# A change to a kernel

A Trainium2 kernel in Tile for eight cores. Each change is traced through the code before it is run; then its result is given, and at the end why.

## The inputs

From the reference program:

~~~python
D_MODEL = 2048
BATCH = 1
SEQ = 256
DEPTH = 1
D_MIX = D_MODEL
A_WIDTH = D_MIX // 2
A_HEADS = 8
A_HEAD_DIM = A_WIDTH // A_HEADS
IDX_HEADS = 16
IDX_DIM = 64
TOPK_MAX = 256
Q_BLOCK = 64
B_WIDTH = D_MIX - A_WIDTH
B_HEADS = 4
B_KEY_WIDTH = B_WIDTH // 2
B_DK = B_KEY_WIDTH // B_HEADS
B_DV = B_WIDTH // B_HEADS
GATE_RANK = 16
GATE_TEMP = 16.0
CHUNK = 64
NUM_BUCKETS = 32
MAX_DISTANCE = 128
EPS = 1e-6
IN_WIDTHS = (A_WIDTH, A_WIDTH, A_WIDTH, A_WIDTH,
             IDX_HEADS * IDX_DIM, IDX_DIM, IDX_HEADS,
             B_KEY_WIDTH, B_KEY_WIDTH, B_WIDTH, B_WIDTH,
             GATE_RANK)
IN_COLS = sum(IN_WIDTHS)
kernel_name = "hymba_dsa_gla_adaln_trunk"
_drawn_inputs = setup_float32
def setup_float32(seed: int = 0) -> dict:
    key = jax.random.key(0)
    ks = jax.random.split(key, 12)
    f32 = jnp.float32
    nrm = lambda k, shape, s: jax.random.normal(k, shape, f32) * s
    return {
        "x": nrm(ks[0], (BATCH, SEQ, D_MODEL), 1.0),
        "c": nrm(ks[1], (BATCH, D_MODEL), 1.0),
        "w_ada": nrm(ks[2], (DEPTH, D_MODEL, 3 * D_MODEL), 0.5 * D_MODEL ** -0.5),
        "b_ada": nrm(ks[3], (DEPTH, 3 * D_MODEL), 0.02),
        "norm_g": 1.0 + nrm(ks[4], (DEPTH, D_MODEL), 0.02),
        "w_in": nrm(ks[5], (DEPTH, D_MODEL, IN_COLS), D_MODEL ** -0.5),
        "w_alpha_up": nrm(ks[6], (DEPTH, GATE_RANK, B_KEY_WIDTH), GATE_RANK ** -0.5),
        "b_alpha": nrm(ks[7], (DEPTH, B_KEY_WIDTH), 0.02),
        "gla_g": 1.0 + nrm(ks[8], (DEPTH, B_DV), 0.02),
        "w_out": nrm(ks[9], (DEPTH, D_MIX, D_MODEL), D_MIX ** -0.5),
        "rel_bias": nrm(ks[10], (NUM_BUCKETS, A_HEADS), 0.5),
        "final_g": 1.0 + nrm(ks[11], (D_MODEL,), 0.02),
    }
def setup_float32(seed=0):
    import zlib
    import numpy as np
    out = dict(_drawn_inputs(seed))
    spreads = {}
    factors = {'b_ada': 3.811,
     'norm_g': 7.565,
     'b_alpha': 30.617,
     'gla_g': 33.376,
     'rel_bias': 3.618,
     'final_g': 8.644}
    for name, (base, spread) in spreads.items():
        noise = np.random.default_rng([zlib.crc32(name.encode()), seed]).standard_normal(out[name].shape)
        drawn = base * np.exp(spread * noise) if base else spread * noise
        out[name] = __import__('jax').numpy.asarray(drawn.astype(out[name].dtype))
    for name, factor in factors.items():
        out[name] = (out[name] * factor).astype(out[name].dtype)
    return out
def setup_inputs():
    return {k: jnp.asarray(v).astype(jnp.bfloat16) for k, v in setup_float32(0).items()}
~~~

## The kernel

This version passes the check below. Lines that stand in the diff are not repeated here, as marked.

~~~python
import math
import numpy as np
from concourse import bass, mybir
from concourse import libnrt as L
BF = mybir.dt.bfloat16
F32 = mybir.dt.float32
SYNC = mybir.DependencyInfo(mybir.DependencyClass.Sync, mybir.DependencyReason.DATA)
ACT = mybir.ActivationFunctionType
OP = mybir.AluOpType
AX = mybir.AxisListType
GROUPS = [list(range(8))]
EIGHT = ("core_a", "core_b", "hbm")
NEG = -(2.0 ** 100)
TAKEN = -(2.0 ** 127)
CLAMP = 16.0 * 80.0
def input_shard_spec():
    return {
        "w_alpha_up": (None, None, ("core_a", "core_b")),
        "b_alpha": (None, ("core_a", "core_b")),
        "gla_g": (None, "hbm"),
        "w_out": (None, None, EIGHT),
        "rel_bias": (None, EIGHT),
        "final_g": (EIGHT,),
    }
def bucket_bounds():
    d = np.arange(256)
    df = np.maximum(d, 1).astype(np.float32)
    large = 16 + (np.log(df / np.float32(16)) / np.float32(math.log(8.0)) * np.float32(16)).astype(np.int32)
    large = np.minimum(large, 31)
    return np.where(d < 16, d, large)
def onehot_table():
    b = bucket_bounds()
    t = np.zeros((33, 384), np.float32)
    for j in range(383):
        d = 255 - j
        if d >= 0:
            t[b[d], j] = 1.0
        else:
            t[32, j] = 1.0
    return t
def selection_table():
    t = np.zeros((128, 32), np.float32)
    for p in range(128):
        t[p, p % 32] = 1.0
    return t
def head_table():
    t = np.zeros((16, 16), np.float32)
# ... lines 48 to 57 stand in the diff
    return t
def peer(arm, r):
    phys = L.logical_to_physical_core_id(arm.logical - arm.logical % 8 + r, arm.node_id_4)
    pa = L.PhysicalAddress.from_phys(phys, node_id=arm.node_id_4)
    return dict(pid=pa.pnc, routing_id=pa.rid, dma_engine_mask=L.get_dma_mask_from_physical(arm.pa.phys, phys))
def arrivals(arm, r):
    phys = L.logical_to_physical_core_id(arm.logical - arm.logical % 8 + r, arm.node_id_4)
    return L.get_dma_mask_from_physical(phys, arm.pa.phys).bit_count()
def kernel(tc, ins, outs):
    nc = tc.nc
    with (
        tc.sbuf_pool(name="sb", bufs=1) as sb,
        tc.tile_pool(name="ps", bufs=8, space=bass.MemoryType.PSUM) as ps,
        tc.tile_pool(name="dr", bufs=1, space=bass.MemoryType.DRAM) as dr,
    ):
        body(tc, nc, ins, outs[0], sb, ps, dr)
def body(tc, nc, ins, out, sb, ps, dr):
    pid = nc.sync.partition_id()
    pid_pe = nc.tensor.partition_id()
    pid_ve = nc.vector.partition_id()
    par = pid % 2
    pair = pid // 2
    PE, DVE, ACTE, POOL, SP = (nc.tensor, nc.vector, nc.scalar, nc.gpsimd, nc.sync)
# ... lines 81 to 86 stand in the diff
        return ps.tile([128, 512], F32, name=name, tag="b")
    def bank16(name):
        return ps.tile([128, 1024], BF, name=name, tag="b")
    def tile(name, shape, dt=F32):
        return sb.tile(shape, dt, name=name)
    modc = tile("modc", [128, 4])
    modall = tile("modall", [128, 8, 4])
    zst = tile("zst", [128, 8, 2, 2, 16])
    zq = tile("zq", [128, 4, 64])
    zbst = tile("zbst", [128, 2, 256])
    zrx = tile("zrx", [128, 2, 256])
    wsl = tile("wsl", [128, 2, 112], BF)
    ws = tile("ws", [128, 8, 224], BF)
    xst = tile("xst", [128, 2, 256])
    qk = tile("qk", [128, 2, 256])
    vst = tile("vst", [128, 2, 256], BF)
    vv = tile("vv", [128, 2, 2, 128], BF)
    yst = tile("yst", [128, 2, 256], BF)
    gg = tile("gg", [128, 2, 256], BF)
    msk = tile("msk", [32, 256], BF)
    mall = tile("mall", [128, 2, 256], BF)
    ssrow = tile("ssrow", [1, 256])
    ssall = tile("ssall", [2, 256])
    mixb = tile("mixb", [128, 256], BF)
    mixball = tile("mixball", [128, 8, 256], BF)
    mixa = tile("mixa", [128, 2, 128], BF)
    mixaall = [tile(f"mixaall{t}", [128, 8, 128], BF) for t in range(2)]
    zall = [tile(f"zall{t}", [128, 8, 256], BF) for t in range(2)]
    zssall = [tile(f"zssall{t}", [128, 8]) for t in range(2)]
    shared = [t[:] for t in (modall, ws, zq, zrx, qk, vv, gg, mall, ssall, mixball, *mixaall, *zall, *zssall)]
    E = mybir.EngineType
    with (
        tc.manual_schedule(engines={E.PE, E.DVE, E.Activation, E.Pool, E.SP}),
        tc.collective(replica_groups=GROUPS, shared_outs=shared, sems=15) as cc,
    ):
        (S_WS, S_MOD, S_Z, S_ZB, S_X, S_V, S_Y, S_M, S_SS, S_MB, S_MA0, S_MA1, S_O0, S_O1, LOC) = cc.sems
        sent = {r: 0 for r in range(8)}
        LINC = POOL.remote_dma_broadcast_local_sem_inc
        def bcast(dst, src, sem, **pat):
            for r in range(8):
                sent[r] += LINC
            return cc.remote_dma_broadcast_einops(dst, src, remote_sem=sem, local_sem=LOC, **pat)
        def exchange(sem, bufs, sends):
            for arm in tc.SwitchCoreId([E.Pool], n=128):
                me = arm.logical % 8
                n = 0
                for r, dst, src in sends(me):
                    to = peer(arm, r)
                    cc.remote_dma(dst, src, remote_sem=sem, local_sem=LOC, **to)
                    n += to["dma_engine_mask"].bit_count()
                if arm.logical < 8:
                    sent[me] += n
                total = sum(arrivals(arm, s) for s in range(8) for r, _, _ in sends(s) if r == me)
                if total:
                    cc.wait_inc(sem, total, acquire=bufs)
        flow = []
        def paced(inst, depth=3):
            if len(flow) >= depth:
                tc.add_manual_dep(inst.ins, flow[-depth], SYNC, reason="bounded number of loads in flight")
            flow.append(inst.ins.name)
        x_sb = tile("x_sb", [128, 2, 2048], BF)
        x_v = ins["x"][0].rearrange("(t p) d -> p t d", p=128)
        ACTE.dma_start(out=x_sb[:, 0, :], in_=x_v[:, 0, :])
        ACTE.dma_start(out=x_sb[:, 1, :], in_=x_v[:, 1, :])
        ACTE.preload_act_table_set("natural_log_exp_and_others")
        crow = tile("crow", [16, 128], BF)
# ... lines 153 to 160 stand in the diff
        onehot = tile("onehot", [33, 384], BF)
        relb = tile("relb", [32, 1], BF)
        for kk in range(0, 16, 4):
            for j in range(2):
                paced(SP.dma_start(out=wss[:, kk:kk + 4, j, :],
                                   in_=w_ada[:, kk:kk + 4, bass.ds(pid * 256 + 2048 * j, 256)]), 5)
            if kk == 0:
                SP.dma_start(out=brow[:], in_=ins["b_ada"].rearrange("o (j c) -> o j c", j=3)[:, :, bass.ds(pid * 256, 256)])
                SP.dma_start(out=gcol[:], in_=ins["norm_g"][0].rearrange("(k p) -> p k", p=128)[:, bass.ds(pid * 2, 2)])
            if kk == 4:
                SP.dma_start(out=relb[:], in_=ins["rel_bias"][:, :])
                SP.dma_start(out=onehot[:], in_=onehot_d[:, :])
        ones = tile("ones", [128, 128], BF)
        DVE.memset(ones[:], 1.0)
        ones32 = tile("ones32", [128, 128])
        DVE.memset(ones32[:], 1.0)
        meanw = tile("meanw", [2, 128])
        DVE.memset(meanw[:], 1.0 / 256.0)
        eps = tile("eps", [128, 1])
        DVE.memset(eps[:], 1e-6)
        qbias = tile("qbias", [128, 1])
        DVE.memset(qbias[:], -0.5 * math.log(128.0))
        DVE.memset(wsl[:, :, 80:96], 0.0)
# ... lines 184 to 195 stand in the diff
            POOL.memset(zssall[t][:], 0.0)
# ... lines 197 to 208 stand in the diff
        DVE.tensor_scalar(csig[:], csig[:], 1.0, None, OP.add)
        DVE.reciprocal(csig[:], csig[:])
        cact_r = tile("cact_r", [16, 128], BF)
        DVE.tensor_tensor(cact_r[:], csig[:], crow[:], OP.mult)
        sq = tile("sq", [128, 2048], BF)
        ssx = tile("ssx", [128, 2])
        rsx = tile("rsx", [128, 2])
        rdg = tile("rdg", [128, 2, 128])
        rbc = tile("rbc", [128, 2, 128])
        uT = tile("uT", [128, 16, 256])
        cT = tile("cT", [128, 16], BF)
        pts = {}
        prb = [None, None]
        def transposes(t):
            for h in range(2):
                pt = pts[t, h] = bank16(f"pxt{t}{h}")
                for k in range(8):
                    kk = 8 * h + k
                    PE.transpose(pt[:, 128 * k:128 * (k + 1)], x_sb[:, t, 128 * kk:128 * (kk + 1)], ident[:])
        def rstd(t):
            ACTE.activation(sq[:], x_sb[:, t, :], ACT.Square, accum_out=ssx[:, t:t + 1])
            ACTE.activation(rsx[:, t:t + 1], ssx[:, t:t + 1], ACT.Ln, scale=1.0 / 2048, bias=eps[:, 0:1])
            ACTE.activation(rsx[:, t:t + 1], rsx[:, t:t + 1], ACT.Exp, scale=-0.5)
        def spread(t):
            DVE.tensor_scalar(rdg[:, t, :], ident32[:], rsx[:, t:t + 1], None, OP.mult)
            prb[t] = bank(f"prb{t}")
            PE.matmul(prb[t][:, 0:128], lhsT=ones32[:], rhs=rdg[:, t, :], start=True, stop=True)
        def spread_copy(t):
            DVE.tensor_copy(out=rbc[:, t, :], in_=prb[t][:, 0:128])
        def scaled(t, h):
            DVE.tensor_tensor(uT[:, 8 * h:8 * h + 8, 128 * t:128 * (t + 1)],
                              pts[t, h][:].rearrange("p (k c) -> p k c", k=8),
                              rbc[:, t, :].unsqueeze(1).to_broadcast([128, 8, 128]), OP.mult)
        transposes(0)
        rstd(0)
        rstd(1)
        pcg = bank16("pcg")
        PE.transpose(pcg[:, 0:16], cact_r[:], ident[0:16, 0:16])
        DVE.tensor_copy(out=cT[:], in_=pcg[:, 0:16])
        spread(0)
        transposes(1)
        spread_copy(0)
        scaled(0, 0)
        spread(1)
        scaled(0, 1)
        spread_copy(1)
        scaled(1, 0)
        scaled(1, 1)
        POOL.tensor_copy(out=relw[0:32, :], in_=relb[:].to_broadcast([32, 128]))
        pmod = bank("pmod")
        warm = bank("warm")
        for k in range(16):
            for j in range(2):
                for h in range(2):
                    c = 2 * j + h
                    PE.matmul(pmod[:, c:c + 1], lhsT=wss[:, k, j, 128 * h:128 * (h + 1)], rhs=cT[:, k:k + 1],
                              start=(k == 0 and c == 0), stop=(k == 15 and c == 3))
            if k == 0:
                for j in range(2):
# ... lines 268 to 280 stand in the diff
        gates = {"mod": made}
        def after(inst, gate):
            tc.add_manual_dep(inst.ins, gates[gate].ins.name, SYNC, reason="leave the queues to the exchange")
        held = SP.dma_start(out=wz[:, 8:12, :], in_=w_in[:, 8:12, bass.ds(wz_off, 256)])
        after(held, "mod")
        paced(held)
        load(wz, w_in, wz_off, (12,))
        wv_off = pair * 256 + par * 4176 + 2048
        load(wv, w_in, wv_off)
        bd = dr.tile([128, 384], BF, name="bd")
        hsel = tile("hsel", [16, 16])
        SP.dma_start(out=hsel[:], in_=head_d[:, :])
        sel = tile("sel", [128, 32])
        SP.dma_start(out=sel[:], in_=sel_d[:, :])
# ... lines 295 to 300 stand in the diff
        SP.dma_start(out=glag[:], in_=ins["gla_g"].rearrange("o p -> p o"))
        xscale = tile("xscale", [128, 1])
        SP.dma_start(out=xscale[:], in_=scale_d[bass.ds(par, 1), :].rearrange("o p -> p o"))
        walpha = tile("walpha", [16, 128], BF)
        SP.dma_start(out=walpha[:], in_=ins["w_alpha_up"][0])
        hT = tile("hT", [128, 16, 256], BF)
        for k in range(16):
            a1 = modall[:, k // 2, k % 2:k % 2 + 1]
            b1 = modall[:, k // 2, 2 + k % 2:3 + k % 2]
            if k in (1, 6, 10, 13):
                POOL.tensor_scalar(hT[:, k, :], uT[:, k, :], a1, b1, OP.mult, OP.add)
            elif k in (2, 5, 8, 12, 15):
                ACTE.activation(hT[:, k, :], uT[:, k, :], ACT.Identity, bias=b1, scale=a1)
            else:
                DVE.tensor_scalar(hT[:, k, :], uT[:, k, :], a1, b1, OP.mult, OP.add)
        def columns(ps_of, w, js, ks):
            for k in ks:
                for j in js:
                    p, first, last = ps_of(j)
                    PE.matmul(p, lhsT=w[:, k, 128 * j:128 * (j + 1)], rhs=hT[:, k, :],
                              start=(k == 0 and first), stop=(k == 15 and last))
        pz = [bank("pz0"), bank("pz1")]
        columns(lambda j: (pz[j][:, 0:256], True, True), wz, (0, 1), range(16))
        def by_rank(a):
            return a.rearrange("p (t r q) -> p r t q", t=2, r=8)
        ACTE.copy(out=zst[:, :, 0], in_=by_rank(pz[0][:, 0:256]))
        gates["z"] = DVE.tensor_copy(out=zst[:, :, 1], in_=by_rank(pz[1][:, 0:256]))
        ACTE.copy(out=zbst[:, 0], in_=pz[0][:, 0:256])
        DVE.tensor_copy(out=zbst[:, 1], in_=pz[1][:, 0:256])
        def zq_sends(me):
            p, i = me // 2, me % 2
            return [(r, zq[:, p, :], zst[:, r].rearrange("p a b c -> p (a b c)")) for r in range(8)] if i == 0 else []
        def zb_sends(me):
            p, i = me // 2, me % 2
            return [(2 * (2 * (p % 2) + j) + e, zrx[:, p // 2], zbst[:, j])
                    for j in range(2) for e in range(2)] if i == 1 else []
        exchange(S_Z, [zq[:]], zq_sends)
        exchange(S_ZB, [zrx[:]], zb_sends)
        wx_off = pair * 256 + par * 1024
# ... lines 340 to 353 stand in the diff
        for k in (8, 12, 0, 4):
            paced(SP.dma_start(out=wo[:, k:k + 4, :], in_=wo_v[:, k:k + 4, :]))
        psm = bank("psm")
        for k in range(16):
            PE.matmul(psm[0:112, 0:256], lhsT=ws[:, k // 2, 112 * (k % 2):112 * (k % 2 + 1)], rhs=hT[:, k, :],
                      start=(k == 0), stop=(k == 15))
# ... lines 360 to 368 stand in the diff
            for k in ks:
# ... lines 370 to 409 stand in the diff
        for i in range(8):
# ... lines 411 to 442 stand in the diff
        POOL.tensor_tensor(qt[:], eq[:], zrx[:, 0], OP.mult)
        px = [bank("px0"), bank("px1")]
        columns(lambda j: (px[j][:, 0:256], True, True), wx, (0, 1), range(16))
        for j in range(2):
            ACTE.activation(xst[:, j, :], px[j][:, 0:256], ACT.Copy, scale=xscale[:, 0:1])
        def x_sends(me):
            p, i = me // 2, me % 2
            return [(2 * p + j, qk[:, i, :], xst[:, j, :]) for j in range(2)]
        exchange(S_X, [qk[:]], x_sends)
        pkt = bank16("pkt")
        for t in range(2):
            PE.transpose(pkt[:, 128 * t:128 * (t + 1)], kt[:, 128 * t:128 * (t + 1)], ident[:])
        pat = bank("pat")
        for t in range(2):
            s = slice(128 * t, 128 * (t + 1))
            PE.matmul(pat[:, s], lhsT=kt[:, s], rhs=qt[:, s], start=True, stop=True)
        ktT = tile("ktT", [128, 2, 128], BF)
        atf = tile("atf", [128, 2, 128], BF)
        ACTE.copy(out=ktT[:], in_=pkt[:, 0:256].rearrange("p (a b) -> p a b", a=2))
        ACTE.copy(out=atf[:], in_=pat[:, 0:256].rearrange("p (a b) -> p a b", a=2))
        atm = tile("atm", [128, 2, 128], BF)
        for t in range(2):
            POOL.affine_select(out=atm[:, t, :], in_=atf[:, t, :], pattern=[[1, 128]], compare_op=OP.is_ge, fill=0.0,
                               base=0, channel_multiplier=-1)
        POOL.memset(atm[0:64, :, 64:128], 0.0)
        inc = sum(bcast(mall[:, t, :], msk[16 * t:16 * (t + 1), :], S_M, repeat="R q s -> S (R q) s") for t in range(2))
        cc.wait_inc(S_M, inc, acquire=[mall[:]])
        py = [bank("py0"), bank("py1")]
        sge = tile("sge", [128, 2, 256])
        ycp = tile("ycp", [128, 2, 256])
        def silu(j):
            ACTE.activation(sge[:, j, :], py[j][:, 0:256], ACT.Exp, scale=-1.0)
            ACTE.activation(sge[:, j, :], sge[:, j, :], ACT.Ln, bias=1.0)
            ACTE.activation(sge[:, j, :], sge[:, j, :], ACT.Exp, scale=-1.0)
            ACTE.copy(out=ycp[:, j, :], in_=py[j][:, 0:256])
            POOL.tensor_tensor(yst[:, j, :], sge[:, j, :], ycp[:, j, :], OP.mult)
        y_of = lambda j: (py[j][:, 0:256], True, True)
        columns(y_of, wy, (0,), range(0, 4))
        pu = [bank("pu0"), bank("pu1")]
        uw = tile("uw", [128, 3, 128])
        for j in range(3):
            lo = 64 * (j % 2)
# ... lines 485 to 499 stand in the diff
            PE.matmul(po[:, s], lhsT=vv[:, 1, t, :], rhs=atm[:, t, :], start=(t == 0), stop=False)
        for j in (1, 2, 3):
            s = slice(64 * j, 64 * (j + 1))
            PE.matmul(po[:, s], lhsT=stm[:, j - 1, :], rhs=qt[:, s], start=False, stop=(j == 3))
        osq = tile("osq", [128, 256], BF)
        osb = tile("osb", [128, 256])
# ... lines 506 to 518 stand in the diff
        dg = tile("dg", [128, 2, 128], BF)
        pT = tile("pT", [128, 384], BF)
        lsl = [slice(0, 128), slice(128, 384)]
        plg = [bank("plg0"), bank("plg1")]
        for t in range(2):
            n = 128 * (t + 1)
# ... lines 525 to 542 stand in the diff
                PE.matmul(pgt[:, h:h + 1], lhsT=wg[:, k, 128 * h:128 * (h + 1)], rhs=cT[:, k:k + 1],
                          start=(k == 0 and h == 0), stop=False)
# ... lines 545 to 550 stand in the diff
        for t in range(2):
            DVE.reciprocal(sm[:, t:t + 1], sm[:, t:t + 1])
# ... lines 553 to 558 stand in the diff
            n = 128 * (t + 1)
            for b in range(t + 1):
                PE.matmul(ppt[t][:, 128 * b:128 * (b + 1)], lhsT=pr[:, 128 * (t + b):128 * (t + b + 1)], rhs=dg[:, t, :],
                          start=(b == 0), stop=(b == t))
            ACTE.copy(out=pT[:, lsl[t]], in_=ppt[t][:, 0:n])
# ... lines 564 to 583 stand in the diff
                          start=(b == 0), stop=(b == t))
            DVE.tensor_tensor(mixa[:, t, :], poa[t][:, 0:128], gg[:, 0, 128 * t:128 * (t + 1)], OP.mult)
            sem = (S_MA0, S_MA1)[t]
            cc.wait_inc(sem, bcast(mixaall[t][:], mixa[:, t, :], sem, repeat="R p f -> S p R f"), acquire=[mixaall[t][:]])
        for k in (8, 12, 0, 4):
            gate(k)
        pyo = [bank("pyo0"), bank("pyo1")]
        def wo_b(t):
            PE.matmul(pyo[t][:, 0:256], lhsT=ident[:], rhs=x_sb[:, t, bass.ds(pid_pe * 256, 256)], start=True, stop=False)
            for r in range(8):
                PE.matmul(pyo[t][:, 0:256], lhsT=mixball[:, r, 128 * t:128 * (t + 1)], rhs=wog[:, 8 + r, :],
                          start=False, stop=False)
        wo_b(0)
        wo_b(1)
        zsq = tile("zsq", [128, 256], BF)
        fs = tile("fs", [128, 2])
        res = tile("res", [128, 2, 2048], BF)
        out_v = out[0].rearrange("(t p) d -> p t d", p=128)
        for t in range(2):
            for r in range(8):
                PE.matmul(pyo[t][:, 0:256], lhsT=mixaall[t][:, r, :], rhs=wog[:, r, :], start=False, stop=(r == 7))
            ACTE.activation(zsq[:], pyo[t][:, 0:256], ACT.Square, accum_out=zssall[t][:, 0:1])
            DVE.tensor_tensor(zall[t][:, 0, :], pyo[t][:, 0:256], fgb[:], OP.mult)
            def o_sends(me):
                if me == 0:
                    return []
                return [(0, zall[t][:, me], zall[t][:, 0]), (0, zssall[t][:, me:me + 1], zssall[t][:, 0:1])]
            exchange((S_O0, S_O1)[t], [zall[t][:], zssall[t][:]], o_sends)
        for t in range(2):
            DVE.tensor_reduce(fs[:, t:t + 1], zssall[t][:], AX.X, OP.add)
            ACTE.activation(fs[:, t:t + 1], fs[:, t:t + 1], ACT.Ln, scale=1.0 / 2048, bias=eps[:, 0:1])
            ACTE.activation(fs[:, t:t + 1], fs[:, t:t + 1], ACT.Exp, scale=-0.5)
            DVE.tensor_scalar(res[:, t, :].rearrange("p (r c) -> p r c", r=8), zall[t][:], fs[:, t:t + 1], None, OP.mult)
            SP.dma_start(out=out_v[:, t, :], in_=res[:, t, :])
        for arm in tc.SwitchCoreId([E.Pool], n=128):
            cc.wait_inc(LOC, sent[arm.logical % 8], block_collective=True)
~~~

## The check

Each version is built for the chip and then run in the instruction-level simulator with its race detector on. The run must end, and the outputs must be finite and agree with the reference within bounds. A version can fail by a data race, a semaphore race, a deadlock, NaN or inf, wrong values, a read of memory that it has not written, or a refusal by the build. The simulator fills memory that was never written with NaN and refuses most reads of bytes that still belong to an earlier tile. Tile gives a tile its slot at its first write; tiles of one tag take their slots in the order in which the code first writes them, while other ready work may be reordered; a deadlock over slots is found when the kernel is built.

## Change 1, to the kernel above

~~~diff
--- before.py
+++ after.py
@@ -48,10 +48,16 @@
     for c in range(4):
         for e in range(2):
             for g in range(2):
-                t[4 * (2 * g + c // 2) + 2 * (c % 2) + e, 4 * c + 2 * e + g] = 1.0
+                t[4 * (2 * g + c // 2) + 2 * (c % 2) + e, 4 * c + 2 * g + e] = 1.0
     return t
 def causal_table():
     return np.where(np.arange(256)[None, :] <= np.arange(256)[:, None], 0.0, NEG).astype(np.float32)
+def decay_table():
+    tri = np.zeros((128, 128), np.float32)
+    for c in (0, 64):
+        tri[c:c + 64, c:c + 64] = -np.triu(np.ones((64, 64)))
+    mid, last = tri[:, [31, 95]], tri[:, [63, 127]]
+    return np.concatenate([tri - np.repeat(mid, 64, axis=1), last - mid, last, mid], axis=1)
 def core_scale_table():
     t = np.ones((2, 128), np.float32)
     t[0, :] = 128.0 ** -0.5
@@ -81,6 +87,7 @@
     onehot_d = nc.inline_tensor(onehot_table().astype(mybir.dt.np(BF)), name="onehot_tab")
     sel_d = nc.inline_tensor(selection_table(), name="sel_tab")
     head_d = nc.inline_tensor(head_table(), name="head_tab")
+    decay_d = nc.inline_tensor(decay_table(), name="decay_tab")
     scale_d = nc.inline_tensor(core_scale_table(), name="cscale_tab")
     causal_d = nc.inline_tensor(causal_table(), name="causal_tab")
     def bank(name):
@@ -153,8 +160,6 @@
         SP.dma_start(out=crow[:], in_=ins["c"][0].rearrange("(k p) -> k p", p=128))
         w_ada = ins["w_ada"][0].rearrange("(k p) c -> p k c", p=128)
         w_in = ins["w_in"][0].rearrange("(k p) c -> p k c", p=128)
-        SP.dma_start(out=wsl[:, :, 0:80], in_=w_in[:, bass.ds(pid * 2, 2), 5120:5200])
-        SP.dma_start(out=wsl[:, :, 96:112], in_=w_in[:, bass.ds(pid * 2, 2), 8272:8288])
         wss = tile("wss", [128, 16, 2, 256], BF)
         brow = tile("brow", [1, 3, 256], BF)
         gcol = tile("gcol", [128, 2], BF)
@@ -184,12 +189,6 @@
         ident = tile("ident", [128, 128], BF)
         POOL.affine_select(out=ident[:], in_=ones[:], pattern=[[-1, 128]], compare_op=OP.is_equal, fill=0.0,
                            base=0, channel_multiplier=1)
-        glaf = tile("glaf", [128, 128], BF)
-        POOL.affine_select(out=glaf[:], in_=ones[:], pattern=[[1, 128]], compare_op=OP.is_ge, fill=0.0,
-                           base=0, channel_multiplier=-1)
-        POOL.memset(glaf[0:64, 64:128], 0.0)
-        ntri = tile("ntri", [128, 128])
-        POOL.tensor_scalar(ntri[:], glaf[:], -1.0, None, OP.mult)
         relw = tile("relw", [33, 128], BF)
         POOL.memset(relw[:], NEG)
         for t in range(2):
@@ -197,12 +196,13 @@
             POOL.memset(zall[t][:], 0.0)
         ident32 = tile("ident32", [128, 128])
         DVE.tensor_copy(out=ident32[:], in_=ident[:])
-        cc.wait_inc(S_WS, bcast(ws[:], wsl[:].rearrange("p a c -> p (a c)"), S_WS, repeat="R p f -> S p R f"), acquire=[ws[:]])
         wz, wx, wv, wy, wg, wo = (tile(n, [128, 16, 256], BF) for n in ("wz", "wx", "wv", "wy", "wg", "wo"))
         def load(dst, src, off, ks=(0, 4, 8, 12)):
             for k in ks:
                 paced(SP.dma_start(out=dst[:, k:k + 4, :], in_=src[:, k:k + 4, bass.ds(off, 256)]))
         wz_off = pair * 256 + par * 1104 + 4096
+        SP.dma_start(out=wsl[:, :, 0:80], in_=w_in[:, bass.ds(pid * 2, 2), 5120:5200])
+        SP.dma_start(out=wsl[:, :, 96:112], in_=w_in[:, bass.ds(pid * 2, 2), 8272:8288])
         load(wz, w_in, wz_off, (0, 4))
         csig = tile("csig", [16, 128])
         ACTE.activation(csig[:], crow[:], ACT.Exp, scale=-1.0)
@@ -268,13 +268,14 @@
                     for h in range(2):
                         PE.matmul(pmod[:, 2 * j + h:2 * j + h + 1], lhsT=brow[0:1, j, 128 * h:128 * (h + 1)],
                                   rhs=ones[0:1, 0:1], start=False, stop=False)
-            if k in (11, 15):
-                for w in range(2):
+            if k in (7, 11, 15):
+                for w in range(3 if k < 15 else 2):
                     PE.matmul(warm[:], lhsT=wss[:, k, 0, 0:128], rhs=wss[:, k - w].rearrange("p a b -> p (a b)"),
                               start=True, stop=True)
         DVE.scalar_tensor_tensor(out=modc[:, 0:2], in0=pmod[:, 2:4], scalar=1.0, in1=gcol[:], op0=OP.add, op1=OP.mult)
         made = DVE.tensor_copy(out=modc[:, 2:4], in_=pmod[:, 0:2])
         cc.wait_inc(S_MOD, bcast(modall[:], modc[:], S_MOD, repeat="R p f -> S p R f"), acquire=[modall[:]])
+        cc.wait_inc(S_WS, bcast(ws[:], wsl[:].rearrange("p a c -> p (a c)"), S_WS, repeat="R p f -> S p R f"), acquire=[ws[:]])
         pb = bank("pb")
         PE.matmul(pb[:, 0:384], lhsT=relw[:], rhs=onehot[:], start=True, stop=True)
         brep = tile("brep", [128, 384], BF)
@@ -295,6 +296,8 @@
         causal = tile("causal", [32, 256])
         for t in range(2):
             SP.dma_start(out=causal[16 * t:16 * (t + 1), :], in_=causal_d[bass.ds(pid * 16 + 128 * t, 16), :])
+        ntri = tile("ntri", [128, 134])
+        SP.dma_start(out=ntri[:], in_=decay_d[:, :])
         barow = tile("barow", [1, 128], BF)
         SP.dma_start(out=barow[:], in_=ins["b_alpha"][:, :])
         glag = tile("glag", [128, 1], BF)
@@ -340,14 +343,13 @@
         held = SP.dma_start(out=wx[:, 0:4, :], in_=w_in[:, 0:4, bass.ds(wx_off, 256)])
         after(held, "z")
         paced(held)
-        ACTE.copy(out=brep[:], in_=pb[:, 0:384])
+        load(wx, w_in, wx_off, (4, 8, 12))
+        load(wy, w_in, pair * 256 + par * 4176 + 3072)
         SP.dma_start(out=bd[:], in_=brep[:])
-        load(wx, w_in, wx_off, (4, 8, 12))
+        load(wg, w_ada, pid * 256 + 4096)
         tb = tile("tb", [128, 256], BF)
         skew = bd[:].rearrange("p j -> (p j)")[127:127 + 383 * 128].rearrange("(p j) -> p j", j=383)
         SP.dma_start(out=tb[:], in_=skew[:, 0:256])
-        load(wy, w_in, pair * 256 + par * 4176 + 3072)
-        load(wg, w_ada, pid * 256 + 4096)
         fgrow = tile("fgrow", [1, 256], BF)
         SP.dma_start(out=fgrow[:], in_=ins["final_g"].rearrange("(o p) -> o p", o=1))
         wo_v = ins["w_out"][0].rearrange("(k p) c -> p k c", p=128)
@@ -360,9 +362,9 @@
         ikT = tile("ikT", [128, 256])
         iwq = tile("iwq", [16, 2, 16])
         baT = tile("baT", [16, 256], BF)
+        for e in range(2):
+            ACTE.copy(out=ikT[64 * e:64 * (e + 1), :], in_=psm[0:64, 0:256])
         DVE.tensor_copy(out=iwq[:].unsqueeze(2), in_=psm[64:80, 0:256].rearrange("h (t r q) -> h t r q", t=2, r=8)[:, :, bass.ds(pid_ve, 1), :])
-        ACTE.copy(out=ikT[0:64, :], in_=psm[0:64, 0:256])
-        DVE.tensor_copy(out=ikT[64:128, :], in_=psm[0:64, 0:256])
         ACTE.copy(out=baT[:], in_=psm[96:112, 0:256])
         pv = bank("pv")
         def v_proj(ks):
@@ -370,40 +372,42 @@
                 for t in range(2):
                     PE.matmul(pv[:, 256 * t:256 * (t + 1)], lhsT=hT[:, k, 128 * t:128 * (t + 1)], rhs=wv[:, k, :],
                               start=(k == 0 and t == 0), stop=(k == 15 and t == 1))
-        v_proj(range(0, 3))
+        v_proj(range(0, 2))
         piw = bank("piw")
         for c in range(4):
             PE.matmul(piw[32 * c:32 * (c + 1), 0:4], lhsT=iwq[:].rearrange("h t q -> h (t q)"), rhs=hsel[:, 4 * c:4 * (c + 1)],
                       start=True, stop=True)
-        selw = tile("selw", [128, 4, 32])
         iwp = tile("iwp", [128, 4])
         DVE.tensor_copy(out=iwp[:], in_=piw[:, 0:4])
-        DVE.tensor_tensor(selw[:], sel[:].unsqueeze(1).to_broadcast([128, 4, 32]),
-                          iwp[:].unsqueeze(2).to_broadcast([128, 4, 32]), OP.mult)
-        v_proj(range(3, 5))
         rl = tile("rl", [128, 4, 256])
+        acc = tile("acc", [128, 256])
         psc = [bank(f"psc{i}") for i in range(4)]
         for g in range(2):
             for e in range(2):
-                PE.matmul(psc[2 * e + g][:, 0:256], lhsT=zq[64 * e:64 * (e + 1), 2 * g:2 * g + 2, :].rearrange("p a b -> p (a b)"),
+                PE.matmul(psc[2 * g + e][:, 0:256], lhsT=zq[64 * e:64 * (e + 1), 2 * g:2 * g + 2, :].rearrange("p a b -> p (a b)"),
                           rhs=ikT[64 * e:64 * (e + 1), :], start=True, stop=True)
-        for g in range(2):
-            ACTE.activation(rl[:, g, :], psc[g][:, 0:256], ACT.Relu)
-            DVE.tensor_scalar(rl[:, 2 + g, :], psc[2 + g][:, 0:256], 0.0, None, OP.max)
+        DVE.tensor_scalar(acc[:], psc[0][:, 0:256], 0.0, iwp[:, 0:1], OP.max, OP.mult)
+        for i in range(1, 4):
+            ACTE.activation(rl[:, i, :], psc[i][:, 0:256], ACT.Relu)
+            DVE.scalar_tensor_tensor(out=acc[:], in0=rl[:, i, :], scalar=iwp[:, i:i + 1], in1=acc[:], op0=OP.mult, op1=OP.add)
+        v_proj(range(2, 4))
         ppre = bank("ppre")
         for t in range(2):
             s = slice(128 * t, 128 * (t + 1))
             PE.matmul(ppre[:, s], lhsT=baT[:, s], rhs=walpha[:], start=(t == 0), stop=False)
             PE.matmul(ppre[:, s], lhsT=ones[0:1, :], rhs=barow[:], start=False, stop=(t == 1))
+        v_proj(range(4, 7))
         psel = bank("psel")
-        for i in (0, 2, 1, 3):
-            PE.matmul(psel[0:32, 0:256], lhsT=selw[:, i, :], rhs=rl[:, i, :], start=(i == 0), stop=(i == 3))
+        PE.matmul(psel[0:32, 0:256], lhsT=sel[:], rhs=acc[:], start=True, stop=True)
         la = tile("la", [128, 256])
         lr = tile("lr", [128, 256])
+        lm = tile("lm", [128, 256])
         ACTE.activation(la[:], ppre[:, 0:256], ACT.Abs)
+        ACTE.activation(la[:], la[:], ACT.Exp, scale=-1.0)
         ACTE.activation(lr[:], ppre[:, 0:256], ACT.Relu, scale=-1.0)
-        ACTE.activation(la[:], la[:], ACT.Exp, scale=-1.0)
         ACTE.activation(la[:], la[:], ACT.Ln, bias=1.0)
+        POOL.tensor_tensor(lm[:], la[:], lr[:], OP.add)
+        ACTE.copy(out=brep[:], in_=pb[:, 0:384])
         work = tile("work", [32, 256])
         top = tile("top", [32, 8, 8])
         DVE.tensor_tensor(work[:], psel[0:32, 0:256], causal[:], OP.add)
@@ -411,32 +415,28 @@
             DVE.max(out=top[:, i, :], in_=work[:])
             DVE.match_replace(out=work[:], in_to_replace=top[:, i, :], in_values=work[:], imm_value=TAKEN)
         DVE.tensor_scalar(msk[:], work[:], TAKEN, NEG, OP.not_equal, OP.mult)
-        v_proj(range(5, 16))
+        v_proj(range(7, 13))
         pbc = bank("pbc")
         for t in range(2):
-            s = slice(128 * t, 128 * (t + 1))
-            PE.matmul(pbc[:, s], lhsT=lr[:, s], rhs=ntri[:], start=(t == 0), stop=False)
-            PE.matmul(pbc[:, s], lhsT=la[:, s], rhs=ntri[:], start=False, stop=(t == 1))
-        bc = tile("bc", [128, 4, 64])
+            PE.matmul(pbc[:, 134 * t:134 * (t + 1)], lhsT=lm[:, 128 * t:128 * (t + 1)], rhs=ntri[:], start=True, stop=True)
+        v_proj(range(13, 16))
+        bc = tile("bc", [128, 2, 134])
+        ACTE.copy(out=bc[:], in_=pbc[:, 0:268].rearrange("p (a b) -> p a b", a=2))
         ACTE.copy(out=vst[:], in_=pv[:].rearrange("p (j t) -> p j t", j=2))
-        ACTE.copy(out=bc[:], in_=pbc[:, 0:256].rearrange("p (a b) -> p a b", a=4))
         def v_sends(me):
             p, i = me // 2, me % 2
             return [(2 * p + j, vv[:, i, t, :], vst[:, t, 128 * j:128 * (j + 1)]) for j in range(2) for t in range(2)]
         exchange(S_V, [vv[:]], v_sends)
-        dd = tile("dd", [128, 4, 64])
-        POOL.tensor_tensor(dd[:], bc[:], bc[:, :, 31:32].to_broadcast([128, 4, 64]), OP.subtract)
-        POOL.tensor_scalar(dd[:], dd[:], CLAMP, -CLAMP, OP.min, OP.max)
-        wlm = tile("wlm", [128, 3, 4])
-        POOL.tensor_tensor(wlm[:, 0, :], bc[:, :, 63], bc[:, :, 31], OP.subtract)
-        POOL.tensor_copy(out=wlm[:, 1, :], in_=bc[:, :, 63])
-        POOL.tensor_copy(out=wlm[:, 2, :], in_=bc[:, :, 31])
+        dd = tile("dd", [128, 2, 128])
+        wlm = tile("wlm", [128, 3, 2, 2])
+        POOL.tensor_scalar(dd[:], bc[:, :, 0:128], CLAMP, -CLAMP, OP.min, OP.max)
+        ACTE.activation(wlm[:].rearrange("p w t c -> p t w c"), bc[:, :, 128:134].rearrange("p t (w c) -> p t w c", w=3), ACT.Exp, scale=1.0 / 16)
+        wl = wlm[:].rearrange("p w t c -> p w (t c)")
         ddf = dd[:].rearrange("p a b -> p (a b)")
         eq = tile("eq", [128, 256])
         ek = tile("ek", [128, 256])
         ACTE.activation(ek[:], ddf, ACT.Exp, scale=-1.0 / 16)
         ACTE.activation(eq[:], ddf, ACT.Exp, scale=1.0 / 16, bias=qbias[:, 0:1])
-        ACTE.activation(wlm[:], wlm[:], ACT.Exp, scale=1.0 / 16)
         qt = tile("qt", [128, 256], BF)
         kt = tile("kt", [128, 256], BF)
         POOL.tensor_tensor(kt[:], ek[:], zrx[:, 1], OP.mult)
@@ -485,15 +485,15 @@
             o = 64 * (j - j % 2)
             PE.matmul(pu[j % 2][:, o:o + 128], lhsT=ktT[lo:lo + 64, j // 2, :], rhs=vv[lo:lo + 64, 1, j // 2, :],
                       start=True, stop=True)
-            ACTE.activation(uw[:, j, :], pu[j % 2][:, o:o + 128], ACT.Copy, scale=wlm[:, 0, j:j + 1])
+            ACTE.activation(uw[:, j, :], pu[j % 2][:, o:o + 128], ACT.Copy, scale=wl[:, 0, j:j + 1])
         stm = tile("stm", [128, 3, 128], BF)
         for j in range(1, 3):
-            DVE.scalar_tensor_tensor(out=uw[:, j, :], in0=uw[:, j - 1, :], scalar=wlm[:, 1, j:j + 1],
+            DVE.scalar_tensor_tensor(out=uw[:, j, :], in0=uw[:, j - 1, :], scalar=wl[:, 1, j:j + 1],
                                      in1=uw[:, j, :], op0=OP.mult, op1=OP.add)
-        DVE.tensor_tensor(stm[:], uw[:], wlm[:, 2, 1:4].unsqueeze(2).to_broadcast([128, 3, 128]), OP.mult)
+        DVE.tensor_tensor(stm[:], uw[:], wl[:, 2, 1:4].unsqueeze(2).to_broadcast([128, 3, 128]), OP.mult)
         columns(y_of, wy, (0,), range(4, 16))
         silu(0)
-        columns(y_of, wy, (1,), range(0, 16))
+        columns(y_of, wy, (1,), range(0, 4))
         po = bank("po")
         for t in range(2):
             s = slice(128 * t, 128 * (t + 1))
@@ -506,13 +506,15 @@
         gcf = tile("gcf", [128, 1])
         ACTE.copy(out=gcf[:], in_=glag[:])
         ACTE.activation(osq[:], po[:, 0:256], ACT.Square)
-        silu(1)
-        def y_sends(me):
-            p, i = me // 2, me % 2
-            return [(2 * p + j, gg[:, i, :], yst[:, j, :]) for j in range(2)]
-        exchange(S_Y, [gg[:]], y_sends)
+        columns(y_of, wy, (1,), range(4, 8))
         pss = bank("pss")
         PE.matmul(pss[0:1, 0:256], lhsT=ones[:, 0:1], rhs=osq[:], start=True, stop=True)
+        ACTE.copy(out=ssrow[:], in_=pss[0:1, 0:256])
+        ACTE.activation(osb[:], po[:, 0:256], ACT.Copy, scale=gcf[:, 0:1])
+        def s_sends(me):
+            p, i = me // 2, me % 2
+            return [(2 * p + j, ssall[i:i + 1, :], ssrow[:]) for j in range(2)]
+        exchange(S_SS, [ssall[:]], s_sends)
         nmx = tile("nmx", [128, 2])
         sm = tile("sm", [128, 2])
         pr = tile("pr", [128, 384], BF)
@@ -525,18 +527,18 @@
             PE.matmul(plg[t][:, 0:n], lhsT=ident[:], rhs=tb[:, 256 - n:256], start=True, stop=False)
             PE.matmul(plg[t][:, 0:n], lhsT=qk[:, 0, 128 * t:128 * (t + 1)], rhs=qk[:, 1, 0:n], start=False, stop=False)
             PE.matmul(plg[t][:, 0:n], lhsT=ident[:], rhs=mall[:, t, 0:n], start=False, stop=True)
-        ACTE.copy(out=ssrow[:], in_=pss[0:1, 0:256])
-        ACTE.activation(osb[:], po[:, 0:256], ACT.Copy, scale=gcf[:, 0:1])
-        def s_sends(me):
-            p, i = me // 2, me % 2
-            return [(2 * p + j, ssall[i:i + 1, :], ssrow[:]) for j in range(2)]
-        exchange(S_SS, [ssall[:]], s_sends)
-        og = tile("og", [128, 256])
-        POOL.tensor_tensor(og[:], osb[:], gg[:, 1, :], OP.mult)
         for t in range(2):
             n = 128 * (t + 1)
             DVE.tensor_reduce(nmx[:, t:t + 1], plg[t][:, 0:n], AX.X, OP.max, negate=True)
             ACTE.activation(pr[:, lsl[t]], plg[t][:, 0:n], ACT.Exp, bias=nmx[:, t:t + 1], accum_out=sm[:, t:t + 1])
+        columns(y_of, wy, (1,), range(8, 16))
+        silu(1)
+        def y_sends(me):
+            p, i = me // 2, me % 2
+            return [(2 * p + j, gg[:, i, :], yst[:, j, :]) for j in range(2)]
+        exchange(S_Y, [gg[:]], y_sends)
+        og = tile("og", [128, 256])
+        POOL.tensor_tensor(og[:], osb[:], gg[:, 1, :], OP.mult)
         pgt = bank("pgt")
         for k in range(16):
             for h in range(2):
@@ -545,6 +547,11 @@
         for h in range(2):
             PE.matmul(pgt[:, h:h + 1], lhsT=brow[0:1, 2, 128 * h:128 * (h + 1)], rhs=ones[0:1, 0:1],
                       start=False, stop=(h == 1))
+        pms = bank("pms")
+        PE.matmul(pms[:, 0:256], lhsT=meanw[:], rhs=ssall[:], start=True, stop=True)
+        rr = tile("rr", [128, 256])
+        ACTE.activation(rr[:], pms[:, 0:256], ACT.Ln, bias=eps[:, 0:1])
+        ACTE.activation(rr[:], rr[:], ACT.Exp, scale=-0.5)
         gtc = tile("gtc", [128, 2])
         gdg = tile("gdg", [128, 2, 128], BF)
         ACTE.copy(out=gtc[:], in_=pgt[:, 0:2])
@@ -553,6 +560,8 @@
             DVE.tensor_scalar(dg[:, t, :], ident[:], sm[:, t:t + 1], None, OP.mult)
         for h in range(2):
             DVE.tensor_scalar(gdg[:, h, :], ident[:], gtc[:, h:h + 1], None, OP.mult)
+        DVE.tensor_tensor(mixb[:], og[:], rr[:], OP.mult)
+        cc.wait_inc(S_MB, bcast(mixball[:], mixb[:], S_MB, repeat="R p f -> S p R f"), acquire=[mixball[:]])
         ppt = [bank("ppt0"), bank("ppt1")]
         poa = [bank("poa0"), bank("poa1")]
         for t in range(2):
@@ -564,20 +573,13 @@
         pg = bank("pg")
         PE.matmul(pg[:, 0:256], lhsT=ones[:], rhs=gdg[:].rearrange("p a b -> p (a b)"), start=True, stop=False)
         PE.matmul(pg[:, 256:512], lhsT=ones[0:1, :], rhs=fgrow[:], start=False, stop=True)
-        pms = bank("pms")
-        PE.matmul(pms[:, 0:256], lhsT=meanw[:], rhs=ssall[:], start=True, stop=True)
-        rr = tile("rr", [128, 256])
         gbc = tile("gbc", [128, 256], BF)
         fgb = tile("fgb", [128, 256])
         wog = tile("wog", [128, 16, 256], BF)
-        ACTE.activation(rr[:], pms[:, 0:256], ACT.Ln, bias=eps[:, 0:1])
-        ACTE.activation(rr[:], rr[:], ACT.Exp, scale=-0.5)
         ACTE.copy(out=gbc[:], in_=pg[:, 0:256])
         ACTE.copy(out=fgb[:], in_=pg[:, 256:512])
         def gate(k):
             DVE.tensor_tensor(wog[:, k:k + 4, :], wo[:, k:k + 4, :], gbc[:].unsqueeze(1).to_broadcast([128, 4, 256]), OP.mult)
-        DVE.tensor_tensor(mixb[:], og[:], rr[:], OP.mult)
-        cc.wait_inc(S_MB, bcast(mixball[:], mixb[:], S_MB, repeat="R p f -> S p R f"), acquire=[mixball[:]])
         for t in range(2):
             for b in range(t + 1):
                 PE.matmul(poa[t][:, 0:128], lhsT=vv[:, 0, b, :], rhs=pT[:, 128 * (t + b):128 * (t + b + 1)],
~~~

### Trace

1. The hunks in order.
   - head_table: column becomes 4c+2g+e. A new decay_table is [128,134], with inline tensor decay_d.
   - wsl's two SP loads move after wz_off. glaf and the old ntri go. The S_WS broadcast moves behind the S_MOD one.
   - Warm matmuls are added at k=7, into bank warm.
   - ntri becomes [128,134] F32, loaded by SP.
   - The ACTE copy pb to brep leaves the wx block. The bd DMA now follows the wx and wy loads, and the tb read follows the wg load.
   - ikT is written by two ACTE copies. v_proj is cut at 2, 4, 7, 13.
   - selw goes; acc [128,256] is new, and psel becomes a single matmul.
   - lm is new. The brep copy reappears after it.
   - pbc is 268 columns wide, bc [128,2,134], wlm [128,3,2,2]; bc is copied before vst.
   - uw and stm read wl. wy columns for j=1 are split. The S_SS, S_Y and S_MB exchanges and pms/rr are reordered.

2. Does the head permutation still pair weight with score? Before, column 4c+2e+g went with `psc[2 * e + g]`. Now column 4c+2g+e goes with `psc[2 * g + e]`. At c=0, g=1, e=0 the row is 8 and the column 2, and psc[2] uses zq[0:64, 2:4]. At c=3, g=1, e=1 the row is 4·3+2+1=15 and the column 15. iwp[32c+q, i] is the weight of score i, and acc sums max(psc_i,0)·iwp_i for i=0..3. `sel` folds p%32, so psel is the same sum. rl[:,0] is unwritten, but the loop runs from 1 and never reads it. The pairing holds.

3. Are the new DVE operands legal? The tensor_scalar on psc[0] has one PSUM tensor and a [128,1] SBUF scalar. Each scalar_tensor_tensor reads rl and acc, both SBUF from partition 0. POOL's lm add reads la and lr, both SBUF. The Trainium skill (GPSIMD engine reference) bars that engine from PSUM, and no new POOL line names a PSUM tile. These are legal.

4. The decay arithmetic. tri holds -1 for row ≤ column in each 64 block. mid is columns 31 and 95, last is columns 63 and 127. The width is 128+2+2+2=134. Output columns 0:128 are cumulative minus mid, which is the old dd. 128:130 is last-mid (wlm 0), 130:132 last (wlm 1), 132:134 mid (wlm 2). The (t c) flattening gives chunk 2t+c, so wl[:,2,1:4] is chunks 1..3. Two `start=True` matmuls share the pbc bank on columns 0:134 and 134:268; 268·4=1072 bytes fit 2048. Does the second start damage the first half? The Trainium skill (PSUM) says first_mm clears bits, not data, and nothing accumulates afterwards. It closes.

5. S_WS. wsl is written by two SP loads and `DVE.memset(wsl[:, :, 80:96], 0.0)`, all ahead of the moved broadcast in the code. Its first reader, psm, comes after the wait that acquires ws. The loads cover 0:80 and 96:112 of 112 columns, so all bytes have writers.

6. Warm at k=7: w=0..2 reads wss[:,7], [:,6], [:,5], rows loaded by the kk=4 trip. At k=15, w=0,1 read 15 and 14. warm itself is never read. No trouble.

7. brep, whose writer moved. The tile is made with `brep = tile("brep", [128, 384], BF)` right after the pb matmul, and the next printed line is `gates = {"mod": made}`. In the old code the order was `ACTE.copy(out=brep[:], in_=pb[:, 0:384])`, then `SP.dma_start(out=bd[:], in_=brep[:])`. In the new code the wx block holds `load(wx, w_in, wx_off, (4, 8, 12))`, `load(wy, ...)`, `SP.dma_start(out=bd[:], in_=brep[:])`, and no copy. The copy now stands after `POOL.tensor_tensor(lm[:], ...)`, which is past the psm matmuls, the index scores and psel.

8. Could the copy still count as the DMA's producer? Both lines are at body level, in no deferred function, so the DMA is traced first. Dependencies come from the access history in trace order. At the DMA, brep has no earlier write, so there is no read-after-write edge. The later copy can only be ordered after the DMA, as a write after a read. No add_manual_dep names brep. Is there another writer? The omitted ranges coincide with the ranges of the diff hunks, whose text is printed; none contains a write to brep besides the copy. The DMA therefore reads 128·384 bf16 elements, 768 bytes per partition, that nobody has written; brep gets its slot only at the later copy.

9. What follows from those bytes? bd feeds tb through `skew`, and tb enters both plg matmuls as an addend to the logits. Memory never written is NaN in the simulator, so had the read been let through, every logit row would be NaN. The unwritten read itself comes first, whichever schedule holds.

10. PSUM slots. pb stays live until the late copy. On PE the live set at psel is at most pb, pv, ppre, psel plus psc banks; acc must be finished before psel, so the four psc banks are already read. At pbc, live tiles are pb, pv, psel or fewer, plus pbc. Counted against eight free slots this fits. bc is now copied before vst, yet pbc needs only lm and ntri, and vst needs only v_proj(13..16) behind it. With slots taken from a free pool there is no cycle.

11. The tail. pms reads both ssall rows after the S_SS wait. og reads gg[:,1] after the S_Y exchange. mixb follows og and rr, and the S_MB wait still precedes wo_b. silu(1) follows columns 8..15 of wy for j=1, with 0..3 and 4..7 before it. No further fault.

12. Weighing. The index, decay and exchange changes close. The brep move does not: its consumer is traced before its only writer, on every schedule. The forecast is a refusal over a read of never-written memory at `SP.dma_start(out=bd[:], in_=brep[:])`, ahead of any NaN it would spread.

Verdict before the run: it reads memory that it has not written, or goes out of bounds (chance of passing: 3 in 100).

### Result

The version read memory that it had not written, or went out of bounds.

~~~text
concourse.bass_interp.WorkerFailure: Worker process crashed during simulation: 1 (exit code 1), 2 (exit code 1), 3 (exit code 1), 4 (exit code 1), 5 (exit code 1), 6 (exit code 1), 7 (exit code 1), 8 (exit code 1)
Worker 1 raised RuntimeError: Attempt to read data for sbuf tensor brep_351 (id: 63) accessed memory that's uninitialized
(The other workers' errors are in this exception's `raised`, and on stderr.)
~~~

## Trying a fix

Steps 7 and 8 found it: `brep_351` is `brep`, read by the `bd` DMA traced before its only writer. A repair must trace copy, `bd` write and `tb` read in that order; moving both DMAs behind the late copy keeps its new place and holds no weight load.

~~~diff
--- before.py
+++ after.py
@@ -346,9 +346,5 @@
         load(wx, w_in, wx_off, (4, 8, 12))
         load(wy, w_in, pair * 256 + par * 4176 + 3072)
-        SP.dma_start(out=bd[:], in_=brep[:])
         load(wg, w_ada, pid * 256 + 4096)
-        tb = tile("tb", [128, 256], BF)
-        skew = bd[:].rearrange("p j -> (p j)")[127:127 + 383 * 128].rearrange("(p j) -> p j", j=383)
-        SP.dma_start(out=tb[:], in_=skew[:, 0:256])
         fgrow = tile("fgrow", [1, 256], BF)
         SP.dma_start(out=fgrow[:], in_=ins["final_g"].rearrange("(o p) -> o p", o=1))
@@ -409,4 +405,8 @@
         POOL.tensor_tensor(lm[:], la[:], lr[:], OP.add)
         ACTE.copy(out=brep[:], in_=pb[:, 0:384])
+        SP.dma_start(out=bd[:], in_=brep[:])
+        tb = tile("tb", [128, 256], BF)
+        skew = bd[:].rearrange("p j -> (p j)")[127:127 + 383 * 128].rearrange("(p j) -> p j", j=383)
+        SP.dma_start(out=tb[:], in_=skew[:, 0:256])
         work = tile("work", [32, 256])
         top = tile("top", [32, 8, 8])
~~~

The copy is now traced before the `bd` DMA, and `tb` is filled before the `plg` matmuls read it, so both waits are recorded. No tile is added, and the PSUM order that already built is unchanged. SP has only its output stores left among the printed lines behind the moved pair. The remaining risk is a second fault, hidden by the early stop, in the reordered exchanges or the decay values. Chance of passing: 88 in 100.

The patched version passed the check.

The run confirms that the patched version passes the whole check, not run on a chip. The patch cures the fault. It gives up the places that the change gave the `bd` write, ahead of the `wg` load, and the `tb` read, just behind that load: on SP both now stand behind the `wg`, `fgrow` and `wo` loads. Putting the copy back before the DMA would serve too, untried, at the price of its late place. No run tested the other hunks one by one.

## Why change 1 failed

The rule that decides: Tile builds its dependencies from the access history in traced order, so a read gets a wait only on writes traced before it. In the kernel before change 1 the ScalarE copy stood directly ahead of the `bd` DMA in the wx block, which gave that DMA its writer.

A chip would be harmed too (not run): by the code, the DMA would carry whatever those SBUF bytes held into `bd`, then through `tb` into both `plg` sums as a wrong position bias, with no error raised.

The trace in hindsight. Steps 7 and 8 decided it, and they hold. Step 9 put the refusal ahead of any spread of NaN, and the message bears that out. Step 10 left the late life of `pb` to a count of slots; the failing version got as far as simulation and the patched version, with the same late copy, passes, which settles that doubt. Steps 1 and 6 leave out that k=11 also gains a third warm matmul, without consequence since `warm` is never read.

To carry over. When a change moves the only write of a tile to a later line, find every read of that tile and check that it still stands after the write in traced order, since Tile gives a read no edge to a writer traced later.
